# A change to a kernel

A Trainium2 kernel in raw Bass. Each change is traced through the code before it is run; then its result is given, and at the end why.

## The inputs

From the reference program:

~~~python
D_MODEL = 1024
BATCH = 1
SEQ = 256
DEPTH = 2
GRID_W = 64
Q_BLOCK = 128
HEAD_DIM = 64
ROPE_THETA = 10000.0
EPS = 1e-6
NEG_INF = -1e30
A_HEADS = 8
A_KV_HEADS = 2
B_HEADS = 8
B_BRANCHES = ((128, 1), (512, 4), (2048, 16))
NUM_BUCKETS = 32
REL_MAX_DISTANCE = 1024
C_HEADS = 16
C_Q_RANK = 256
C_KV_RANK = 128
C_NOPE_DIM = 64
C_ROPE_DIM = 32
C_V_DIM = 64
D_FF = 4 * D_MODEL
A_Q_W = A_HEADS * HEAD_DIM
A_KV_W = A_KV_HEADS * HEAD_DIM
B_W = B_HEADS * HEAD_DIM
AB_IN_W = A_Q_W + 2 * A_KV_W + 3 * B_W
AB_OUT_IN = A_Q_W + B_W
C_DOWN_W = C_Q_RANK + C_KV_RANK + C_ROPE_DIM
C_QK_DIM = C_NOPE_DIM + C_ROPE_DIM
C_OUT_IN = C_HEADS * C_V_DIM
N_EVEN = (DEPTH + 1) // 2
N_ODD = DEPTH // 2
N_MIXERS = 4
RMS_EPS = 1e-6
D_FF_2 = ((8 * D_MODEL // 3 + 255) // 256) * 256
DA_HEAD_DIM = 64
DA_HEADS = D_MODEL // (2 * DA_HEAD_DIM)
DA_QBLOCK = 128
RT_HEADS = 4
RT_KEY_DIM = D_MODEL // RT_HEADS
RT_VAL_DIM = 2 * RT_KEY_DIM
RT_CHUNK = 128
SG_WIDTH = 3 * D_MODEL
SG_GROUPS = 8
def setup_inputs(seed=0):
    out = dict(first_inputs(seed))
    for name, value in second_inputs(seed + 1).items():
        if name != "x":
            out[name + "_2"] = value
    return out
def setup_inputs(seed=0):
    import zlib
    import numpy as np
    out = dict(_drawn_inputs(seed))
    spreads = {}
    factors = {'norm_mix_g': 4.603,
     'a_q_norm_g': 8.0,
     'a_k_norm_g': 8.0,
     'c_q_norm_g': 8.0,
     'c_kv_norm_g': 4.633,
     'ffn1_norm_2': 3.913,
     'ffn2_norm_2': 5.488,
     'da_q_gain_2': 7.313,
     'da_k_gain_2': 7.709,
     'da_subln_2': 10.739,
     'rt_subln_2': 58.045}
    for name, (base, spread) in spreads.items():
        noise = np.random.default_rng([zlib.crc32(name.encode()), seed]).standard_normal(out[name].shape)
        drawn = base * np.exp(spread * noise) if base else spread * noise
        out[name] = __import__('jax').numpy.asarray(drawn.astype(out[name].dtype))
    for name, factor in factors.items():
        out[name] = (out[name] * factor).astype(out[name].dtype)
    return out
~~~

## The kernel

This version passes the check below. Parts that the changes do not touch are left out, as marked.

~~~python
from contextlib import ExitStack
import math
import numpy as np
import concourse.bass as bass
from concourse import mybir
F32 = mybir.dt.float32
F32R = mybir.dt.float32r
BF16 = mybir.dt.bfloat16
ALU = mybir.AluOpType
ACT = mybir.ActivationFunctionType
AX_X = mybir.AxisListType.X
P = 128
T = 256
TB = T // P
# ... lines 15 to 90 left out
def program(nc, weights, x, gains, columns, consts, rel_bias, lam, rope_gain, scratch, out):
    with ExitStack() as ctx:
# ... lines 93 to 139 left out
        ups = ctx.enter_context(nc.psum_tensor("ups", [P, 4, 512], F32))
        up = [ups[:, k, :] for k in range(4)]
        accs = ctx.enter_context(nc.psum_tensor("accs", [P, 4, 512], F32))
# ... lines 143 to 165 left out
        def S(name):
            if name not in SEMS:
                SEMS[name] = sem(name)
            return SEMS[name]
        def W(part, n, k, lo, hi, width=IN_W):
            return part[:, n % SPLIT, k * width + lo:k * width + hi]
        def first_high(act, part):
# ... lines 173 to 177 left out
            nc.scalar.copy(whi[:, 0, half], raw[:, 0, half]).then_inc(S("first_half") if part == 0 else hi_ready, 1)
# ... lines 179 to 186 left out
        def split_high(act, m, i=None):
# ... lines 188 to 190 left out
            nc.scalar.copy(whi[:, m % SPLIT, :], raw[:, m % RAW, :]).then_inc(hi_ready, 1)
# ... lines 192 to 200 left out
        def project_features(n, bank, blocks=(0, 1)):
# ... lines 202 to 220 left out
        def project_tokens(n, bank, lo=0, hi=IN_W, blocks=range(TB)):
# ... lines 222 to 260 left out
        def stay_warm(count):
            for _ in range(count):
                nc.tensor.matmul(up[3][:, :], zero[:, 0:P], zero[:, :], start=True, stop=True)
        def first_tokens(pe, n, q, bank):
            def part(t, first, low):
                for k in range(first, first + 4):
                    dst = bank[:, t * T:(t + 1) * T]
                    if low:
# ... lines 269 to 275 left out
                return mm if low else None
# ... lines 277 to 337 left out
        def first_wide(pe, n, q):
            def part(first, low):
                for j in range(2):
                    bank = accs[:, j, 0:T]
                    for k in range(first, first + 4):
                        if low:
# ... lines 344 to 350 left out
                return mm if low else None
# ... lines 352 to 364 left out
        def in_banks(second):
            return up[2 * second], up[2 * second + 1]
# ... lines 367 to 376 left out
        def turn_part(pe, q, b):
# ... lines 378 to 382 left out
            for c in range(4):
                f = (b // 2) * D + (4 * (b % 2) + c) * P
                mm = nc.tensor.transpose(up[b][:, c * P:(c + 1) * P], rows[:, f:f + P], ident)
# ... lines 386 to 404 left out
        def take_high(act, q, parts):
            for b in parts:
# ... lines 407 to 409 left out
                nc.scalar.copy(xh[:, c:c + 4, t * P:(t + 1) * P],
                               up[b][:, :].rearrange("p (c n) -> p c n", c=4)).then_inc(xh_ready, 1)
        def first_side(act, parts):
            for b in parts:
                t, c0 = b // 2, 4 * (b % 2)
                act.wait_ge(turned, b + 1)
                for c in range(4):
                    ins = nc.scalar.activation(xh[:, c0 + c, t * P:(t + 1) * P], up[b][:, c * P:(c + 1) * P],
                                               ACT.Copy, scale=first_cols[:, c0 + c:c0 + c + 1])
                ins.then_inc(xh_ready, 1)
        def first_rest(dve, parts):
            for b in parts:
                t, c0 = b // 2, 4 * (b % 2)
                dve.wait_ge(xh_ready, b + 1)
                for c in range(4):
                    side = xh[:, c0 + c, t * P:(t + 1) * P].bitcast(F32)
                    ins = nc.vector.scalar_tensor_tensor(xl[:, c0 + c, t * P:(t + 1) * P], up[b][:, c * P:(c + 1) * P],
# ... lines 427 to 481 left out
        def half_bias(dve, s):
            dve.wait_ge(sum_ready, tick(s, 1))
            nc.vector.tensor_scalar(half_sum[:, :], ssq[:, 1:2], 1.0 / D, EPS, ALU.mult, ALU.add
                                    ).then_inc(half_ready, 1)
        def raw_stats(dve, s):
            half_bias(dve, s)
            dve.wait_ge(sum_ready, tick(s, 2))
            nc.vector.tensor_scalar(mean_eps[:, s % 2, 0:1], ssq[:, 0:1], 1.0 / D, EPS, ALU.mult, ALU.add
                                    ).then_inc(half_ready, 1)
            dve.wait_ge(half_ready, STATS[s] + 2)
            nc.vector.scalar_tensor_tensor(mean_eps[:, s % 2, 1:2], ssq[:, 2:3], 1.0 / D, half_sum[:, :],
                                           ALU.mult, ALU.add).then_inc(half_ready, 1)
        def final_stats(dve):
# ... lines 495 to 500 left out
            nc.vector.scalar_tensor_tensor(half_sum[:, :], final_ssq[:, 1:2], 1.0 / D, final_eps[:, 1:2],
                                           ALU.mult, ALU.add).then_inc(half_ready, 1)
            nc.vector.scalar_tensor_tensor(mean_eps[:, second, 0:1], final_ssq[:, 0:1], 1.0 / D, final_eps[:, 0:1],
                                           ALU.mult, ALU.add).then_inc(half_ready, 1)
            dve.wait_ge(half_ready, STATS[FINAL_Q + 1] + 2)
            nc.vector.scalar_tensor_tensor(mean_eps[:, second, 1:2], final_ssq[:, 2:3], 1.0 / D, half_sum[:, :],
                                           ALU.mult, ALU.add).then_inc(half_ready, 1)
# ... lines 508 to 517 left out
        def take_low(dve, q, parts):
            for b in parts:
# ... lines 520 to 522 left out
                nc.vector.tensor_tensor(xl[:, c:c + 4, t * P:(t + 1) * P],
                                        up[b][:, :].rearrange("p (c n) -> p c n", c=4),
# ... lines 525 to 568 left out
        def add_piece(dve, u, p, n, factor):
# ... lines 570 to 582 left out
            nc.vector.scalar_tensor_tensor(
                h[:, t, lo:hi], accs[:, 2 * t + lo // 512:2 * t + hi // 512, :].rearrange("p a n -> p (a n)"),
                factor, h[:, t, lo:hi], ALU.mult, ALU.add).then_inc(h_ready, 1)
# ... lines 586 to 595 left out
        row_scale = sub_o[:, 0:T]
# ... lines 597 to 638 left out
        def spread_rows(pe, name):
# ... lines 640 to 643 left out
            mm.then_inc(S("row_spread"), 1)
# ... lines 645 to 663 left out
        def feed_scalar(act, name, kind, s, i, per):
# ... lines 665 to 675 left out
            if kind == "mlp":
                act.wait_ge(slab_used, after(n + 1, i, RAW))
                nc.scalar.copy(flat2(slot), first_parts if begin else sum_parts(g == 1)[1]).then_inc(S("feed_side"), 1)
            elif j == 0:
                act.wait_ge(slab_used, after(n + 1, i, RAW))
                nc.scalar.copy(flat2(slot), first_parts if begin else sum_parts(0)[1]).then_inc(S("feed_side"), 1)
            else:
# ... lines 683 to 685 left out
                nc.scalar.copy(flat2(side), sum_parts(1)[1]).then_inc(S("feed_side"), 1)
            if j == (kind != "mlp"):
                act.wait_ge(S("feed_hidden"), after(FED[name] + g + 1, i, per))
                nc.scalar.copy(hidh[:, g % per, :, :].rearrange("p a n -> p (a n)"), slot
                               ).then_inc(S("feed_hidden_high"), 1)
        def feed_vector(dve, name, kind, s, i, per):
# ... lines 692 to 702 left out
            def whole(part, second):
                if begin:
                    dve.sem_inc(S("feed_sum"), 1)
                else:
                    nc.vector.tensor_tensor(flat2(part), sum_parts(second)[0], flat2(part), ALU.add
# ... lines 708 to 714 left out
            else:
                dve.wait_ge(S("feed_side"), after(SIDES[name] + 2 * g + j + 1, i, 2 * per))
                whole(slot if j == 0 else side, j)
                if j == 0:
                    if begin:
                        dve.wait_ge(S("row_spread"), ROWS[name] + 1)
                        nc.vector.tensor_copy(row_scale, accs[:, 0, 0:T]).then_inc(S("row_root"), 1)
                        dve.wait_ge(S("row_root"), ROWS[name] + 1)
                    dve.wait_ge(S("feed_sum"), after(SUMS[name] + 3 * g + 1, i, 3 * per))
                    nc.vector.tensor_tensor(flat2(slot), flat2(slot),
                                            row_scale.unsqueeze(1).broadcast_to([P, 2, T]), ALU.mult
# ... lines 726 to 740 left out
        va = big[:, 13 * T:14 * T].rearrange("p (t n) -> p t n", t=TB)
# ... lines 742 to 758 left out
        roped_tok = big[:, 36 * T:38 * T]
        cross_tok = big[:, 38 * T:40 * T]
# ... lines 761 to 775 left out
        def head_bank(u):
            return up[u % 2]
        turn_bank, value_bank = up[2], up[3]
# ... lines 779 to 784 left out
        def ab_tensor(pe):
# ... lines 786 to 804 left out
            def turn_kind(i):
                kind = KINDS[i]
                pe.wait_ge(S("ab_roped"), i + 1)
                if i >= 1:
                    pe.wait_ge(S("ab_taken"), i)
                tok = tok_view(roped_tok, kind)
# ... lines 811 to 834 left out
            def turn(u):
                pe.wait_ge(S("att_probs"), TB * (u + 1))
# ... lines 837 to 843 left out
            def values(c):
# ... lines 845 to 851 left out
                for kb in range(TB):
                    for m in range(2):
                        v = (va[:, kb, 64 * m:64 * m + 64] if c < A_PAIRS
# ... lines 855 to 865 left out
            for t in range(TB):
                mm = spread(up[2][:, t * P:(t + 1) * P], rstd[:, t:t + 1])
            mm.then_inc(S("row_spread"), 1)
# ... lines 869 to 876 left out
            pe.wait_ge(S("row_root"), 1)
# ... lines 878 to 887 left out
            scores(6)
            turn(11)
            pe.wait_ge(lo_ready, n_abo + 1)
            pe.wait_ge(S("ab_plain"), 4)
            pe.wait_ge(S("ab_v"), 3)
            pe.wait_ge(S("att_o_low"), 2)
            out_piece(0, blocks=(0,))
            values(5)
            out_piece(0, blocks=(1,)).then_inc(slab_used, 1)
            turn(12)
            scores(7)
            turn(13)
            pe.wait_ge(lo_ready, n_abo + 2)
            pe.wait_ge(S("att_o_low"), 4)
            out_piece(1, blocks=(0,))
            values(6)
            turn(14)
            out_piece(1, blocks=(1,), halves=(0,))
            turn(15)
            out_piece(1, blocks=(1,), halves=(1,)).then_inc(slab_used, 1)
            values(7)
            pe.wait_ge(S("att_o_low"), 6)
            last_slabs(pe, n_abo + 2, ab_features(2), ab_features(3), 1,
                       ready=lambda: pe.wait_ge(S("att_o_low"), 8))
        def ab_scalar(act):
            def high(s):
                split_high(act, n_ab + s)
            def square(i):
                kind = KINDS[i]
                act.wait_ge(slab_used, n_ab + i + 1)
                if i >= 1:
                    act.wait_ge(S("ab_sums"), i)
                nc.scalar.activation(tok_view(square_tok, kind), kind_bank(kind), ACT.Square).then_inc(S("ab_sq"), 1)
            def root(i):
                act.wait_ge(S("ab_sums"), i + 1)
                act.wait_ge(S("scale_ready"), SCALES.index("ab_eps") + 1)
                g = GROUPS[KINDS[i]]
                for t in range(TB):
                    ins = nc.scalar.activation(std8[:, i % 2, g * t:g * t + g], sums8[:, i % 2, g * t:g * t + g],
                                               ACT.Sqrt, bias=eps_ab[:, t:t + 1], scale=1.0 / HD)
                ins.then_inc(S("ab_std"), 1)
            def take(i):
                act.wait_ge(S("ab_turned"), i + 1)
                dst = ka[:, 0, :] if i == 0 else qa[:, 2 * i - 2:2 * i, :].rearrange("p c n -> p (c n)")
                nc.scalar.copy(dst, accs[:, 3, 0:T if i == 0 else 2 * T]).then_inc(S("ab_taken"), 1)
            def v_copy(s, dst, lo):
                act.wait_ge(slab_used, n_ab + s + 1)
                act.wait_ge(rstd_ready, ROOTS[0] + 1)
                for t in range(TB):
                    ins = nc.scalar.activation(dst[:, t, :], ab_bank(s)[:, t * T + lo:(t + 1) * T], ACT.Copy,
                                               scale=rstd[:, t:t + 1])
                ins.then_inc(S("ab_v"), 1)
            def exps(u):
                act.wait_ge(S("att_neg_max"), u + 1)
                if 4 <= u < A_HEADS:
                    act.wait_ge(S("att_turned"), u - 3)
                for b in range(TB):
                    dst = prob4[:, u % 4, b * T:(b + 1) * T]
                    src = dst if u >= A_HEADS else head_bank(u)[:, b * T:(b + 1) * T]
                    nc.scalar.activation(dst, src, ACT.Exp, bias=nmx[:, u % 4, b:b + 1], scale=HD ** -0.5,
                                         accum_out=den[:, u % 4, b:b + 1]).then_inc(S("att_exp"), 1)
            def turned_copy(u):
                act.wait_ge(S("att_turned"), u + 1)
                if u >= 2:
                    act.wait_ge(S("att_o"), u - 1)
                nc.scalar.copy(hid[:, u % 2, :], turn_bank[:, :]).then_inc(S("att_turned_copy"), 1)
# ... lines 954 to 965 stand in the diff
            take(0)
            square(2)
            take(1)
# ... lines 969 to 974 stand in the diff
            for c in range(1, 8):
                if c == 3:
                    v_copy(5, vb[:, :, 0:IN_W], 0)
                if c == 6:
                    v_copy(8, vb[:, :, IN_W:2 * IN_W], 0)
                turned_copy(2 * c - 1)
                exps(2 * c)
                exps(2 * c + 1)
                o_high(c - 1)
                if c == 1:
                    take(2)
                if c == 7:
                    turned_copy(2 * c)
                high(5 + c)
                if c < 7:
                    turned_copy(2 * c)
            turned_copy(15)
            o_high(7)
            high(13)
        def ab_vector(dve):
            def low(s):
                split_low(dve, n_ab + s)
            def sums(i):
                kind = KINDS[i]
                dve.wait_ge(S("ab_sq"), i + 1)
                g = GROUPS[kind]
                nc.vector.tensor_reduce(sums8[:, i % 2, 0:TB * g],
                                        square_tok[:, 0:TB * g * HD].rearrange("p (g n) -> p g n", n=HD),
                                        AX_X, ALU.add).then_inc(S("ab_sums"), 1)
            def normed(i):
                kind = KINDS[i]
                g = GROUPS[kind]
                dve.wait_ge(S("ab_std"), i + 1)
                nc.vector.reciprocal(rstd8[:, i % 2, 0:TB * g], std8[:, i % 2, 0:TB * g]).then_inc(S("ab_rstd"), 1)
                dve.wait_ge(S("ab_rstd"), i + 1)
                unit = by_head(tok_view(unit_tok, kind))
                scale = rstd8[:, i % 2, 0:TB * g].rearrange("p (t h) -> p t h", t=TB).unsqueeze(3).broadcast_to(
                    [P, TB, g, HD])
                nc.vector.tensor_tensor(unit, by_head(kind_bank(kind)), scale, ALU.mult).then_inc(S("ab_normed"), 1)
            def roped(i):
                normed(i)
                kind = KINDS[i]
                g = GROUPS[kind]
                w = g * HD
                unit, cross, dst = (by_head(tok_view(tile, kind)) for tile in (unit_tok, cross_tok, roped_tok))
                dve.wait_ge(S("ab_normed"), i + 1)
                if i >= 1:
                    dve.wait_ge(S("ab_turned"), i)
                at = 2 * (kind == "k")
                cos, sin = (rope_tab[:, at + k, :, :].unsqueeze(2).broadcast_to([P, TB, g, HD]) for k in range(2))
                nc.vector.tensor_tensor(dst, unit, cos, ALU.mult).then_inc(S("ab_turns"), 1)
                h2 = HD // 2
                for lo in (0, h2):
                    nc.vector.tensor_tensor(cross[:, :, :, lo:lo + h2], unit[:, :, :, h2 - lo:HD - lo],
                                            sin[:, :, :, lo:lo + h2], ALU.mult).then_inc(S("ab_turns"), 1)
                dve.wait_ge(S("ab_turns"), 3 * (i + 1))
                flat, flat_cross = roped_tok[:, 0:TB * w], cross_tok[:, 0:TB * w]
                nc.vector.tensor_tensor(flat, flat, flat_cross, ALU.add).then_inc(S("ab_roped"), 1)
            def plain(i):
                s = (3, 4, 6, 7)[i]
                at = 2 * (i >= 2)
                dst = (qb, kb_)[i % 2][:, at:at + 2, :]
                dve.wait_ge(slab_used, n_ab + s + 1)
                nc.vector.tensor_tensor(dst, ab_bank(s).rearrange("p (c n) -> p c n", c=2),
                                        row_scale.unsqueeze(1).broadcast_to([P, 2, T]), ALU.mult
                                        ).then_inc(S("ab_plain"), 1)
            def front(u):
                dve.wait_ge(S("att_scores"), u + 1)
                if u < A_HEADS:
                    nc.vector.tensor_reduce(mx[:, u % 4, :], head_bank(u).rearrange("p (b n) -> p b n", b=TB), AX_X,
                                            ALU.max).then_inc(S("att_max"), 1)
                    dve.wait_ge(S("att_max"), u + 1)
                else:
                    i = u - A_HEADS
                    if i == 0:
                        dve.wait_ge(S("rel_read"), 16)
                    dve.wait_ge(S("att_turned"), u - 3)
                    for b in range(TB):
                        nc.vector.tensor_tensor_reduce(
                            prob4[:, u % 4, b * T:(b + 1) * T], head_bank(u)[:, b * T:(b + 1) * T],
                            toep[:, i, (1 - b) * P:(1 - b) * P + T], 1.0, -3.0e38, ALU.add, ALU.max,
                            mx[:, u % 4, b:b + 1]).then_inc(S("att_biased"), 1)
                    dve.wait_ge(S("att_biased"), TB * (i + 1))
                nc.vector.tensor_scalar(nmx[:, u % 4, :], mx[:, u % 4, :], -(HD ** -0.5), None,
                                        ALU.mult).then_inc(S("att_neg_max"), 1)
            def back(u):
                dve.wait_ge(S("att_exp"), TB * (u + 1))
                nc.vector.reciprocal(rden[:, u % 4, :], den[:, u % 4, :]).then_inc(S("att_rden"), 1)
                dve.wait_ge(S("att_rden"), u + 1)
                for b in range(TB):
                    pb = prob4[:, u % 4, b * T:(b + 1) * T]
                    nc.vector.tensor_scalar(pb, pb, rden[:, u % 4, b:b + 1], None,
                                            ALU.mult).then_inc(S("att_probs"), 1)
            def o_low(c):
# ... lines 1069 to 1100 stand in the diff
                if c in (1, 2, 4, 5):
                    plain((1, 2, 4, 5).index(c))
                back(2 * c)
                o_low(c - 1)
                back(2 * c + 1)
                low(5 + c)
            o_low(7)
        def table_tensor(pe):
            pe.wait_ge(S("rel_loaded"), 48)
            nc.tensor.matmul(up[3][:, :], rel_sb[:, :], hot_sb[:, :], start=True,
                             stop=True).then_inc(S("rel_table"), 1)
        def table_vector(dve):
            dve.wait_ge(S("rel_table"), 1)
            nc.vector.scalar_tensor_tensor(tab_sb[:, :], up[3][:, :], 8.0, cnt_sb[:, :],
                                           ALU.mult, ALU.add).then_inc(S("rel_sum"), 1)
        rel_sb = sb("rel_sb", [NB, P])
        hot_sb = sub_rstd[0:NB, :]
        cnt_sb = sub_o[:, :]
        tab_sb = sub_rstd[:, :]
        COPIES = P // B_HEADS
        n_c = FIRST["c_in"]
        n_co = FIRST["c_out"]
        C_BASE = A_HEADS + B_HEADS
        cqh, cql, ckh, ckl = hidh[:, 0, :, :], hidl[:, 0, :, :], hidh[:, 1, 0, :], hidl[:, 1, 0, :]
        cq_tok = xn[:, 0:2 * T]
        ckv_tok = xn[:, 2 * T:4 * T].rearrange("p (t n) -> p t n", t=TB)
        c_junk = xn[:, 4 * T:5 * T]
        kr_rows = xn[:, 6 * T:7 * T]
        q_ropes = hid[:, 2, :]
        scale_c = sb("scale_c", [P, TB])
        c_sums = sb("c_sums", [P, 2, TB])
        def c_tensor(pe):
            def down_turn(dst, tok):
                for c in range(2):
                    for t in range(TB):
                        mm = nc.tensor.transpose(dst[:, c * T + t * P:c * T + (t + 1) * P],
                                                 tok[:, t * T + c * P:t * T + (c + 1) * P], ident)
                return mm
            def queries(s, w, bank):
                for m in range(2):
                    j = 2 * w + m
                    for k in range(2):
                        mm = three(bank[:, m * T:(m + 1) * T],
                                   W(whi, n_c + s, k, j * P, (j + 1) * P, 768),
                                   W(wlo, n_c + s, k, j * P, (j + 1) * P, 768),
                                   cqh[:, k, :], cql[:, k, :], k == 0, k == 1)
                return mm
            def keys(w, bank):
                n = n_c + 3
                for m in range(2):
                    j = 2 * w + m
                    mm = three(bank[:, m * T:(m + 1) * T], whi[:, n % SPLIT, j * P:(j + 1) * P],
                               wlo[:, n % SPLIT, j * P:(j + 1) * P], ckh, ckl, True, True)
                return mm
            def vals(t, hf, bank):
                n = n_c + 3
                sl = slice(1024 + hf * 512, 1536 + hf * 512)
                return three(bank, ckh[:, t * P:(t + 1) * P], ckl[:, t * P:(t + 1) * P],
                             whi[:, n % SPLIT, sl], wlo[:, n % SPLIT, sl], True, True)
            def query_turn(s, bank):
                pe.wait_ge(S("c_taken"), (1, 7)[s])
                nc.tensor.matmul(bank, rotc, q_ropes, start=True, stop=True).then_inc(S("c_qrot"), 1)
            def scores(c):
                if c >= 1:
                    pe.wait_ge(S("att_exp"), TB * (C_BASE + 2 * c))
                for b in range(TB):
                    for m in range(2):
# ... lines 1168 to 1175 left out
            def turn(u):
                pe.wait_ge(S("att_probs"), TB * (C_BASE + u + 1))
# ... lines 1178 to 1199 left out
            down_turn(up[0], cq_tok).then_inc(S("c_turned"), 1)
# ... lines 1201 to 1206 left out
            down_turn(up[1], xn[:, 2 * T:4 * T]).then_inc(S("c_turned"), 1)
            queries(2, 1, accs[:, 0, :]).then_inc(slab_used, 1)
            pe.wait_ge(S("c_kr"), 1)
            nc.tensor.matmul(up[3][:, 0:T], rotc, kr_rows, start=True, stop=True).then_inc(S("c_krot"), 1)
            query_turn(0, up[2])
# ... lines 1212 to 1291 left out
        def c_scalar(act):
            def gained(dst, src, column):
                return nc.scalar.activation(dst, src, ACT.Copy, scale=cols[:, column:column + 1])
            def root(i):
                act.wait_ge(S("c_sq"), i + 1)
                for t in range(TB):
                    ins = nc.scalar.activation(std8[:, i, t:t + 1], c_sums[:, i, t:t + 1], ACT.Sqrt,
                                               bias=eps_ab[:, t:t + 1], scale=1.0 / (C_RANK if i else P))
                ins.then_inc(S("c_std"), 1)
            def ropes(bank):
                nc.scalar.copy(q_ropes, bank).then_inc(S("c_taken"), 1)
            def heads(dst, first, bank):
                nc.scalar.copy(dst[:, first:first + 2, :], bank.rearrange("p (c n) -> p c n", c=2)
# ... lines 1305 to 1313 left out
            def turned_copy(u):
                act.wait_ge(S("att_turned"), C_BASE + u + 1)
                act.wait_ge(S("att_o"), C_BASE + u - 1)
                nc.scalar.copy(hid[:, u % 2, :], turn_bank[:, :]).then_inc(S("att_turned_copy"), 1)
            def o_high(c):
                act.wait_ge(S("att_o"), C_BASE + 2 * c + 2)
                nc.scalar.copy(xh[:, c, :], value_bank[:, 0:T]).then_inc(S("att_o_high"), 1)
# ... lines 1321 to 1323 left out
            nc.scalar.copy(cq_tok, accs[:, 0, :]).then_inc(S("c_down"), 1)
            split_high(act, n_c + 3)
            act.wait_ge(S("c_turned"), 1)
            for c in range(2):
                ins = gained(cqh[:, c, :], up[0][:, c * T:(c + 1) * T], G_CQ + c)
# ... lines 1329 to 1335 left out
            root(0)
# ... lines 1337 to 1344 left out
            nc.scalar.copy(kr_rows, up[1][:, T:2 * T]).then_inc(S("c_kr"), 1)
            gained(ckh, up[1][:, 0:T], G_CKV).then_inc(S("c_xh"), 1)
            root(1)
# ... lines 1348 to 1408 left out
        def c_vector(dve):
            def query_rope(s, bank):
# ... lines 1411 to 1418 left out
                nc.vector.tensor_tensor(qr_c[:, 2 * s:2 * s + 2, :], q_cos, cross, ALU.add
                                        ).then_inc(S("c_qrope"), 1)
            def v_copy(t, hf, bank):
                nc.vector.tensor_copy(vc[:, t, hf * 512:hf * 512 + 512], bank).then_inc(S("c_v"), 1)
# ... lines 1423 to 1429 left out
            def back(u):
# ... lines 1431 to 1433 left out
                for b in range(TB):
                    pb = prob4[:, u % 4, b * T:(b + 1) * T]
                    nc.vector.tensor_scalar(pb, pb, rden[:, u % 4, b:b + 1], None,
                                            ALU.mult).then_inc(S("att_probs"), 1)
# ... lines 1438 to 1447 left out
            for c in range(2):
                ins = nc.vector.scalar_tensor_tensor(cql[:, c, :], up[0][:, c * T:(c + 1) * T],
# ... lines 1450 to 1463 left out
            nc.vector.scalar_tensor_tensor(ckl, up[1][:, 0:T], cols[:, G_CKV:G_CKV + 1], ckh.bitcast(F32),
                                           ALU.mult, ALU.subtract).then_inc(S("c_xl"), 1)
            dve.wait_ge(S("c_krot"), 1)
            nc.vector.tensor_tensor(sub_o[:, T:2 * T], up[3][:, 0:T], sinC, ALU.mult).then_inc(S("c_kmul"), 1)
            dve.wait_ge(S("c_kmul"), 1)
            dve.wait_ge(S("c_cos"), 2)
            nc.vector.tensor_tensor(kr_c, kr_cos, sub_o[:, T:2 * T], ALU.add).then_inc(S("c_krope"), 1)
            query_rope(0, up[2])
# ... lines 1472 to 1478 left out
            v_copy(0, 0, accs[:, 2, :])
# ... lines 1480 to 1482 left out
            v_copy(1, 0, accs[:, 3, :])
# ... lines 1484 to 1492 left out
            v_copy(0, 1, accs[:, 2, :])
# ... lines 1494 to 1511 left out
            v_copy(1, 1, accs[:, 3, :])
# ... lines 1513 to 1546 left out
        score_banks = (up[0], up[1])
        o_bank = up[3]
        qk_bank = {"q": accs[:, 2, :], "k": up[1][:, :]}
        def prob_bank(u):
            return up[2] if u < DA_HEADS - 1 else up[1]
        def o_turned_bank(r):
            return up[2] if r < PAIRS - 1 else up[0]
# ... lines 1554 to 1700 left out
        def da_scalar(act):
            def high(s):
                split_high(act, n_d + s)
            def v_copy(p):
                act.wait_ge(slab_used, n_d + 3 * p + 3)
                if p >= 2:
                    act.wait_ge(S("d_values"), 2 * (p - 1))
                act.wait_ge(rstd_ready, ROOTS[6] + 1)
                for t in range(TB):
                    ins = nc.scalar.activation(vd[:, p % 2, t, :], v_bank[:, t * T:(t + 1) * T], ACT.Copy,
                                               scale=rstd[:, t:t + 1])
                ins.then_inc(S("d_v"), 1)
# ... lines 1713 to 1720 left out
            def root(p, t):
                act.wait_ge(S("d_sums"), 2 * p + t + 1)
                act.wait_ge(S("scale_ready"), SCALES.index("eps") + 1)
                nc.scalar.activation(std8[:, t, :], ssum8[:, t, :], ACT.Sqrt, bias=eps_raw[:, t:t + 1],
                                     scale=1.0 / HD).then_inc(S("d_std"), 1)
# ... lines 1726 to 1738 left out
            def prob_copy(u):
# ... lines 1740 to 1742 left out
                nc.scalar.copy(turned_prob[:, u % 2, :], prob_bank(u)[:, 0:CAUSAL]).then_inc(S("d_prob_taken"), 1)
# ... lines 1744 to 1753 left out
            high(2)
            raw_root_scalar(act, 6)
            high(3)
            square(0, 0)
            square(0, 1)
            root(0, 0)
            root(0, 1)
            high(4)
            take("q", 0)
            take("k", 0)
            for p in range(1, PAIRS):
# ... lines 1765 to 1767 left out
                v_copy(p - 1)
# ... lines 1769 to 1774 left out
                high(s + 2)
# ... lines 1776 to 1781 left out
                high(s + 3)
                square(p, 1)
                root(p, 0)
                root(p, 1)
                high(s + 4)
# ... lines 1787 to 1790 left out
            v_copy(3)
# ... lines 1792 to 1794 left out
            high(14)
            o_high(2)
            exps(7)
            high(15)
# ... lines 1799 to 1804 left out
            high(16)
        def da_vector(dve):
            def low(s):
                split_low(dve, n_d + s)
            def sums(p, t):
                dve.wait_ge(S("d_sq"), 2 * p + t + 1)
                nc.vector.tensor_reduce(ssum8[:, t, :], sq_tok[:, t, :].rearrange("p (g n) -> p g n", n=HD),
                                        AX_X, ALU.add).then_inc(S("d_sums"), 1)
# ... lines 1813 to 1822 left out
            def biased(u):
# ... lines 1824 to 1826 left out
                for m in range(2):
                    dve.wait_ge(S("d_scores"), 2 * u + m + 1)
                    for b in range(TB):
                        nc.vector.tensor_tensor_reduce(
                            probd[:, u % 2, m, span(b)], score_banks[m][:, span(b)], slope_dist[:, u % 2, span(b)],
                            1.0, -3.0e38, ALU.add, ALU.max, mx[:, 2 * (u % 2) + m, b:b + 1]
# ... lines 1833 to 1837 left out
            def combined(u):
# ... lines 1839 to 1847 left out
                for b in range(TB):
                    first = probd[:, u % 2, 0, span(b)]
                    nc.vector.scalar_tensor_tensor(first, probd[:, u % 2, 1, span(b)], rlam[:, u % 2, b:b + 1],
                                                   first, ALU.mult, ALU.add).then_inc(S("d_probs"), 1)
            def o_mean(r):
                dve.wait_ge(S("d_o_sq"), r + 1)
                nc.vector.tensor_reduce(osum[:, :], oq_tok.rearrange("p (g n) -> p g n", n=P), AX_X, ALU.add
# ... lines 1855 to 1857 left out
                nc.vector.scalar_tensor_tensor(omean[:, :], osum[:, :], 1.0 / P,
                                               oeps[:, r % 2, :, :].rearrange("p t h -> p (t h)"),
                                               ALU.mult, ALU.add).then_inc(S("d_o_mean"), 1)
# ... lines 1861 to 1870 left out
            def o_low(r):
                dve.wait_ge(S("d_o_high"), r + 1)
                high = o_high_of(r).rearrange("p c n -> p (c n)")
                nc.vector.scalar_tensor_tensor(o_low_of(r).rearrange("p c n -> p (c n)"),
                                               o_turned_bank(r)[:, :], ls[:, 4:5], high.bitcast(F32),
                                               ALU.mult, ALU.subtract).then_inc(S("d_o_low"), 1)
            low(2)
# ... lines 1878 to 1882 left out
            low(3)
            sums(0, 0)
            sums(0, 1)
            normed(0, 0)
            normed(0, 1)
            low(4)
            for p in range(1, PAIRS):
# ... lines 1890 to 1901 left out
                low(s + 2)
                combined(u + 1)
                sums(p, 0)
                sums(p, 1)
                normed(p, 0)
                normed(p, 1)
                low(s + 3)
                low(s + 4)
# ... lines 1910 to 1916 left out
            low(14)
            low(15)
# ... lines 1919 to 1924 left out
        def lambda_sums(dve):
            dve.wait_ge(lam_loaded, 16)
            for k in range(2):
                nc.vector.tensor_tensor_reduce(sub_rstd[:, k * HD:(k + 1) * HD], lamb[:, 2 * k * HD:(2 * k + 1) * HD],
                                               lamb[:, (2 * k + 1) * HD:(2 * k + 2) * HD], 1.0, 0.0,
                                               ALU.mult, ALU.add, ls[:, k:k + 1]).then_inc(S("lam_sums"), 1)
            nc.vector.tensor_scalar(ls[:, 4:5], cols[:, G_SUB:G_SUB + 1], 1.0 - LAM_INIT, None,
                                    ALU.mult).then_inc(S("lam_step"), 1)
        def lambda_vector(dve):
# ... lines 1934 to 1936 left out
            nc.vector.tensor_scalar(ls[:, 3:4], ls[:, 5:6], -LAM_INIT, None, ALU.add).then_inc(S("lam_step"), 1)
# ... lines 1938 to 1963 left out
        def pair_bank(p):
            return up[1] if p < 3 or p % 2 else up[0]
        def rt_tensor(pe):
# ... lines 1967 to 2004 left out
            def scores(u):
# ... lines 2006 to 2008 left out
                for kb in range(TB):
                    for c in range(2):
                        mm = nc.tensor.matmul(up[0][:, kb * T + kb * P:(kb + 1) * T],
# ... lines 2012 to 2014 left out
            def values(u):
# ... lines 2016 to 2019 left out
                for t in range(TB):
                    for kb in range(t + 1):
                        at = kb * T + t * P
                        mm = nc.tensor.matmul(up[2 + t], att_rt[:, u % 2, at:at + P], v_rt[:, u % 2, kb, :],
# ... lines 2024 to 2062 left out
        def rt_scalar(act):
            def stats(u):
                act.wait_ge(S("r_values"), u + 1)
                for t in range(TB):
                    ins = nc.scalar.activation(rt_junk[:, t, :], up[2 + t], ACT.Square, accum_out=rt_sums[:, t:t + 1])
# ... lines 2068 to 2095 left out
            for m in range(RT_HEADS * RT_SLABS):
# ... lines 2097 to 2102 left out
                if j in (2, 3):
# ... lines 2104 to 2106 left out
                    nc.scalar.copy(side_view((q_rt, k_rt)[j - 2]), pair_sides(j)[1]).then_inc(S("rt_copied"), 1)
# ... lines 2108 to 2118 left out
        def rt_vector(dve):
            def decayed(u):
# ... lines 2121 to 2123 left out
                for sl in (slice(0, T), slice(T + P, 2 * T)):
                    ins = nc.vector.tensor_tensor(att_rt[:, u % 2, sl], up[0][:, sl], decay[:, u, sl], ALU.mult)
                ins.then_inc(S("r_decayed"), 1)
            def gated(u):
# ... lines 2128 to 2131 left out
                for t in range(TB):
                    ins = nc.vector.scalar_tensor_tensor(on_rt[:, u, t, :], up[2 + t], rstd8[:, 0, t:t + 1],
# ... lines 2134 to 2149 left out
            for m in range(RT_HEADS * RT_SLABS):
# ... lines 2151 to 2158 left out
                    for t in range(TB):
                        ins = nc.vector.tensor_scalar(v_rt[:, u % 2, t, :], pair_of(0)[t], rt_square[:, t:t + 1],
                                                      None, ALU.mult)
                    ins.then_inc(S("rt_v"), 1)
                if j in (2, 3):
                    added = side_view((q_rt, k_rt)[j - 2])
                    dve.wait_ge(S("rt_copied"), 2 * u + j - 1)
                    nc.vector.tensor_tensor(added, pair_sides(j)[0], added, ALU.add).then_inc(S("rt_added"), 1)
                if j == 4:
                    decayed(u)
                if m in (8, 9, 14):
                    low_pair((8, 9, 14).index(m))
            gated(RT_HEADS - 1)
            for s in range(5):
                split_low(dve, n_ro + s + 2)
                low_pair(s + 3)
            split_low(dve, n_ro + 7)
        def features(c):
            return (lambda k: xh[:, c + k, :]), (lambda k: xl[:, c + k, :])
        block = ctx.enter_context(nc.Block())
        @block.sync
        def _(sp):
            sp.dma_start(h[:, 0, :], x[0, 0:P, :]).then_inc(x_loaded[0], 16)
            sp.dma_start(raw[:, 0, 0:SLAB // 2], weights[0][:, 0:SLAB // 2]).then_inc(S("first_half"), 16)
            sp.dma_start(h[:, 1, :], x[0, P:T, :]).then_inc(x_loaded[1], 16)
            sp.dma_start(raw[:, 0, SLAB // 2:SLAB], weights[0][:, SLAB // 2:SLAB]).then_inc(raw_loaded[0], 16)
            for n in range(1, RAW):
                sp.dma_start(raw[:, n, :], weights[n]).then_inc(raw_loaded[n], 16)
            turns = SLABS // RAW - 1
            with sp.Fori(0, turns) as i:
                for j in range(RAW):
                    sp.wait_ge(lo_ready, i * RAW + (j + 1))
                    sp.dma_start(raw[:, j, :], weights[bass.ds(i * RAW + (RAW + j), 1), :, :].rearrange(
                        "a p n -> p (a n)")).then_inc(raw_loaded[j], 16)
            for n in range((turns + 1) * RAW, SLABS):
                sp.wait_ge(lo_ready, n - RAW + 1)
                sp.dma_start(raw[:, n % RAW, :], weights[n]).then_inc(raw_loaded[n % RAW], 16)
            END_PIECES = PIECES[0:2] + ((1, 512, 768), (1, 768, D))
            for p, (t, lo, hi) in enumerate(END_PIECES):
                sp.wait_ge(h_ready, tick(11, 0) + p)
                sp.dma_start(out[0, t * P:(t + 1) * P, lo:hi], h[:, t, lo:hi]).then_inc(out_stored, 16)
            sp.wait_ge(out_stored, 16 * len(END_PIECES))
        @block.gpsimd
        def _(pool):
            nc.gpsimd.memset(zero[:, :], 0.0).then_inc(filled, 1)
            nc.gpsimd.memset(eps[:, :], EPS).then_inc(filled, 1)
            pool.wait_ge(x_loaded[0], 16)
            pool.dma_start(rope_rows[:, :], rope_gain.broadcast_to([P, 4 * HD])).then_inc(S("rope_rows"), 16)
            pool.wait_ge(x_loaded[1], 16)
            pool.dma_start(rel_sb[:, :].rearrange("p (c h) -> p c h", h=B_HEADS),
                           rel_bias.unsqueeze(1).broadcast_to([NB, COPIES, B_HEADS])).then_inc(S("rel_loaded"), 16)
            pool.dma_start(hot_sb, consts[0:NB, C_HOT:C_HOT + REL]).then_inc(S("rel_loaded"), 16)
            pool.dma_start(cnt_sb, consts[:, C_CNT:C_CNT + REL]).then_inc(S("rel_loaded"), 16)
            pool.wait_ge(S("rope_rows"), 16)
            pool.wait_ge(S("rope_loaded"), 16)
            for k in range(4):
                nc.gpsimd.tensor_tensor(
                    rope_tab[:, k, :, :], rope_angle[:, k % 2, :, :],
                    rope_rows[:, k * HD:(k + 1) * HD].unsqueeze(1).broadcast_to([P, TB, HD]), ALU.mult
                ).then_inc(S("rope_ready"), 1)
            pool.dma_start(cols[:, :], columns[:, 0:G_ALL]).then_inc(cols_loaded, 16)
            pool.dma_start(lamb[:, :], lam.broadcast_to([P, 4 * HD])).then_inc(lam_loaded, 16)
            pool.wait_ge(S("rel_sum"), 1)
            spread_to = bass.AP(scratch.tensor, 0, [[REL, P], [COPIES * B_HEADS * REL, B_HEADS], [1, REL]])
            pool.dma_start(spread_to, tab_sb.unsqueeze(1).broadcast_to([P, B_HEADS, REL])).then_inc(S("rel_stored"), 16)
            unit, cross, dst = (by_head(tok_view(tile, "q1")) for tile in (unit_tok, cross_tok, roped_tok))
            cos, sin = (rope_tab[:, k, :, :].unsqueeze(2).broadcast_to([P, TB, 4, HD]) for k in range(2))
# ... lines 2226 to 2232 stand in the diff
                                        sin[:, :, :, lo:lo + HD // 2], ALU.mult).then_inc(S("rope_ready"), 1)
            pool.wait_ge(S("rope_ready"), 7)
            pool.wait_ge(S("rel_stored"), 16)
            diagonals = bass.AP(scratch.tensor, P - 1, [[B_HEADS * REL - 1, P], [REL, B_HEADS], [1, WIN]])
            pool.dma_start(toep, diagonals).then_inc(S("rel_read"), 16)
            for q in range(1, 10):
                pool.wait_ge(xn_ready, 3 * q)
                s = q if q < FINAL_Q else q + 1
                pool.dma_start(gain[:, :], gains[s:s + 1, :].broadcast_to([P, D])).then_inc(gain_loaded, 16)
                if q == 2:
                    c_pool(pool)
                if q == FINAL_Q:
                    pool.wait_ge(S("feed_hidden_low"), FED["mlp1"] + 1)
                    pool.dma_start(final_gain, gains[4:5, :].broadcast_to([P, D])).then_inc(S("final_gain"), 16)
                    pool.wait_ge(S("final_gain"), 16)
                    pool.wait_ge(gain_loaded, 16 * q)
                    nc.gpsimd.tensor_tensor(gain[:, :], gain[:, :], final_gain, ALU.mult
                                            ).then_inc(S("gains_joined"), 1)
                    pool.wait_ge(xn_ready, 3 * q + 2)
                    nc.gpsimd.tensor_tensor(h_gained[:, 0, :], h[:, 0, :], final_gain, ALU.mult
                                            ).then_inc(S("final_first"), 1)
                    pool.wait_ge(S("final_first"), 1)
                    pool.wait_ge(S("final_second"), 2)
                    pool.wait_ge(S("final_rstd"), 1)
                    pool.wait_ge(xn_ready, 3 * q + 3)
                    pool.wait_ge(sum_ready, tick(FINAL_Q, 2))
                    for t, lo, hi in PIECES:
                        nc.gpsimd.tensor_scalar(h[:, t, lo:hi], h_gained[:, t, lo:hi], final_rstd[:, t:t + 1], None,
                                                ALU.mult).then_inc(h_ready, 1)
                if q == 5:
                    pool.wait_ge(tabs_loaded, 32)
                    for u in range(DA_HEADS):
                        if u >= 2:
                            pool.wait_ge(S("d_biased"), 4 * (u - 1))
                        nc.gpsimd.tensor_scalar(slope_dist[:, u % 2, :], dist, 8.0 * 2.0 ** (-8.0 * (u + 1) / DA_HEADS),
                                                None, ALU.mult).then_inc(S("d_slope"), 1)
                if q == 6:
                    pool.wait_ge(S("d_slope"), DA_HEADS)
                    pool.dma_start(tabs[:, :], consts[:, C_DEC:C_ALL]).then_inc(S("decay_loaded"), 16)
        @block.scalar
        def _(act):
            act.dma_start(first_in[:, :], columns[:, G_ALL:G_ALL + KC + P]).then_inc(mats_loaded, 16)
            act.wait_ge(filled, 2)
            bring_table(ACT.Sqrt)
            act.wait_ge(x_loaded[0], 16)
            act.dma_start(tabs[:, 0:T], consts[:, C_TAB:C_TAB + T]).then_inc(S("rope_loaded"), 16)
            raw_scalar(act, 0, 0, FIRST["ab_in"])
            act.dma_start(tabs[:, 2 * T:C_DEC - C_TAB], consts[:, C_TAB + 2 * T:C_DEC]).then_inc(tabs_loaded, 16)
            act.dma_start(mats[:, :], consts[:, P:5 * P]).then_inc(tabs_loaded, 16)
            ab_scalar(act)
            norm_scalar(act, 1, 1, FIRST["mlp0"])
            run_feed(act, "mlp0", "mlp", feed_scalar)
            norm_scalar(act, 2, 2, FIRST["c_in"])
            c_scalar(act)
            norm_scalar(act, 3, 3, FIRST["mlp1"])
            run_feed(act, "mlp1", "mlp", feed_scalar)
            norm_scalar(act, FINAL_Q, FINAL_Q, FIRST["swi0"])
            run_feed(act, "swi0", "swi", feed_scalar)
            norm_scalar(act, 5, 6, FIRST["da_in"])
            da_scalar(act)
            norm_scalar(act, 6, 7, FIRST["swi1"])
            run_feed(act, "swi1", "swi", feed_scalar)
            norm_scalar(act, 7, 8, FIRST["swi2"])
            run_feed(act, "swi2", "swi", feed_scalar)
            norm_scalar(act, 8, 9, FIRST["rt_in"])
            rt_scalar(act)
            norm_scalar(act, 9, 10, FIRST["swi3"])
            run_feed(act, "swi3", "swi", feed_scalar)
        @block.vector
        def _(dve):
# ... lines 2303 to 2326 left out
            for k, lo in enumerate((512, 768)):
                if k == 0:
                    dve.wait_ge(slab_used, SLABS)
                nc.vector.scalar_tensor_tensor(h[:, 1, lo:lo + 256], accs[:, 3, lo - 512:lo - 256],
                                               scale_out[:, SCALED[9] % 2, 1:2],
                                               h[:, 1, lo:lo + 256], ALU.mult, ALU.add).then_inc(h_ready, 1)
# ... lines 2333 to 2489 left out
~~~

## The check

Each version is built for the chip and then run in the instruction-level simulator with its race detector on. The run must end, and the outputs must be finite and agree with the reference within bounds. A version can fail by a data race, a semaphore race, a deadlock, NaN or inf, wrong values, a read of memory that it has not written, or a refusal by the build. The simulator fills memory that was never written with NaN and refuses most reads of bytes that still belong to an earlier tile.

## Change 1, to the kernel above

~~~diff
--- before.py
+++ after.py
@@ -954,12 +954,12 @@
             def o_high(c):
                 act.wait_ge(S("att_o"), 2 * c + 2)
                 nc.scalar.copy(ab_high(c), value_bank[:, 0:T]).then_inc(S("att_o_high"), 1)
-            high(2)
             raw_root_scalar(act, 0)
             square(0)
-            high(3)
+            high(2)
             v_copy(0, va, P)
             root(0)
+            high(3)
             square(1)
             high(4)
             root(1)
@@ -969,6 +969,9 @@
             high(5)
             root(2)
             bring_table(ACT.Exp)
+            act.wait_ge(S("row_spread"), 1)
+            act.wait_ge(S("rel_sum"), 1)
+            nc.scalar.copy(row_scale, up[2][:, 0:T]).then_inc(S("row_root"), 1)
             exps(0)
             exps(1)
             turned_copy(0)
@@ -1069,32 +1072,29 @@
                 dve.wait_ge(S("att_o_high"), c + 1)
                 nc.vector.tensor_tensor(ab_low(c), value_bank[:, 0:T], ab_high(c).bitcast(F32),
                                         ALU.subtract).then_inc(S("att_o_low"), 1)
-            low(2)
             raw_root(dve, 0)
             dve.wait_ge(half_ready, STATS[0] + 3)
             nc.vector.tensor_scalar(eps_ab[:, :], mean_eps[:, 0, :], EPS, None, ALU.mult
                                     ).then_inc(S("scale_ready"), 1)
             sums(0)
+            low(2)
             dve.wait_ge(S("rope_ready"), 4)
             roped(0)
             sums(1)
             low(3)
             roped(1)
+            low(4)
+            sums(2)
             dve.wait_ge(S("rel_loaded"), 48)
             table_vector(dve)
-            dve.wait_ge(S("rel_sum"), 1)
-            dve.wait_ge(S("row_spread"), 1)
-            nc.vector.tensor_copy(row_scale, up[2][:, 0:T]).then_inc(S("row_root"), 1)
-            low(4)
-            sums(2)
             normed(2)
             front(0)
             front(1)
+            dve.wait_ge(S("rope_ready"), 7)
+            nc.vector.tensor_tensor(roped_tok, roped_tok, cross_tok, ALU.add).then_inc(S("ab_roped"), 1)
             back(0)
             back(1)
             low(5)
-            dve.wait_ge(S("rope_ready"), 7)
-            nc.vector.tensor_tensor(roped_tok, roped_tok, cross_tok, ALU.add).then_inc(S("ab_roped"), 1)
             for c in range(1, 8):
                 front(2 * c)
                 front(2 * c + 1)
@@ -2226,7 +2226,6 @@
             pool.wait_ge(S("rope_ready"), 4)
             pool.wait_ge(S("ab_normed"), 3)
             pool.wait_ge(S("ab_turned"), 2)
-            pool.wait_ge(S("att_probs"), 2 * TB)
             nc.gpsimd.tensor_tensor(dst, unit, cos, ALU.mult).then_inc(S("rope_ready"), 1)
             for lo in (0, HD // 2):
                 nc.gpsimd.tensor_tensor(cross[:, :, :, lo:lo + HD // 2], unit[:, :, :, HD // 2 - lo:HD - lo],
~~~

### Trace

1. The hunks in order.
   - Scalar front: `high(2)` moves behind `square(0)`, and `high(3)` behind `root(0)`.
   - Scalar after `bring_table(ACT.Exp)`: waits on `row_spread` and `rel_sum`, then a copy of `up[2][:, 0:T]` (128 × 256 fp32) into `row_scale`, with `row_root` +1.
   - Vector: `low(2)` moves behind `sums(0)`. `low(4)` and `sums(2)` move ahead of `table_vector`. The `row_scale` copy and its two waits go. The `roped_tok` add with its `rope_ready` 7 wait moves ahead of `back(0)`.
   - Pool: the wait `att_probs` >= 4 goes.

2. Does the front deadlock? `square(0)` waits `slab_used` n_ab+1, which is slab 0, and `high(2)` concerns a later slab. Scalar now runs square(0), high(2), v_copy(0), root(0), high(3). Vector runs raw_root, eps_ab, sums(0), low(2), roped(0). `sums(0)` needs `ab_sq` 1, issued before high(2). `root(0)` needs `ab_sums` 1 and `scale_ready`, both ahead of low(2). `low(2)` needs high(2), ahead of root(0). The two queues admit an order. Calls for slabs 2, 3, 4 keep their sequence on both engines, so the `hi_ready` and `lo_ready` counts keep their meaning.

3. Middle trips. `low(3)` follows sums(1); sums(1) needs square(1), which is behind high(3). `roped(1)` needs root(1), behind high(4), and `ab_turned` 1. Then `low(4)` finds its high part done. `sums(2)` needs square(2), behind take(0) and slab 2's `slab_used` n_ab+3. Slab 2's high and low parts come earlier. Vector no longer does the table before sums(2); the tensor lines that might demand `rel_sum` before slab 2 are left out.

4. Can the new scalar waits cycle? `rel_sum` comes from table_vector, which follows sums(2); sums(2) needs square(2), earlier than root(2) on the scalar queue. Table_vector itself needs `rel_table` and `rel_loaded` 48, neither awaiting `row_root` in the printed lines. `normed(2)` comes after it and needs root(2), which is earlier than the copy. `front(0)` needs scores, and exps(0) follows the copy. The tensor queue has `pe.wait_ge(S("row_root"), 1)`, ahead of `scores(6)`; what stands just before and after it is left out. If slab 3 stood behind it and high(5) needed slab 3, there would be a cycle; `SPLIT` and the order there are not printed, so no such finding can be made.

5. Are the copy's operands safe? `cnt_sb = sub_o[:, :]` overlaps `row_scale = sub_o[:, 0:T]`. The last reader of cnt_sb is table_vector, which raises `rel_sum` on completion, and scalar waits for it. The pool's spreading DMA reads `tab_sb`, which is sub_rstd, so it is disjoint. `up[2]` holds the spread rows, closed by `row_spread`. Its next printed writer is turn(0) through `turn_bank`, which waits `att_probs` 2; those come from exps, behind the copy, and tensor also waits `row_root`. ScalarE may read PSUM, and the Trainium skill's activation page says copy is filler in every table set, so Exp's table stays good.

6. Vector lost its own write of row_scale; who orders `plain(0)` now? Its explicit wait is only `slab_used`. Before it, vector runs front(2), waiting `att_scores` 3. Scores for head 2 reuse up[0] after exps(0), and the tensor queue's `row_root` wait precedes the later score work as far as printed. Back(0) also waits `att_exp` 2, raised by exps that scalar starts after the copy; the Trainium skill's PSUM page calls that queue strict FIFO. The probabilities behind turn(0) and values carry the same chain. Closed through `row_root`, with the exact place of scores(1) unseen.

7. Increment count of `row_root`: one removed, one added, still 1 before `ROWS` offsets apply.

8. Pool without `att_probs`: it writes roped_tok and cross_tok, and reads unit_tok and rope_tab. `ab_turned` 2 means turn_kind(1) has read roped_tok, and turn_kind(1) waited `ab_roped` 2, raised by the add that reads cross_tok. `ab_normed` 3 covers unit_tok. Nothing printed makes prob data overlap big[36T:40T].

9. The early add waits `rope_ready` 7, that is 4 + 3 products. Pool needs rel_sum, ab_normed 3 and ab_turned 2, all ahead of the add. With the old wait this would cycle with back(0); its removal opens it. `ab_roped` reaches 3 earlier, and turn_kind(2) still waits `ab_taken` 2.

10. Table read of up[3] is later. Its next printed overwriter, values(0), needs probabilities from back, behind table_vector; warm-up placement is left out.

11. No fault follows from the printed lines. The riskiest new access is the scalar write of row_scale over cnt_sb, read by plain; `act.wait_ge(S("rel_sum"), 1)` closes the overwrite and the tensor's `row_root` wait the reads. The residue is an unseen tensor order that could deadlock. The forecast is a pass.

Verdict before the run: it passes the check (chance of passing: 77 in 100).

### Result

The version passed the check. It also gave the right result on a Trainium2 chip.

## Why change 1 passed

A near version failed with a data race:

~~~text
PsumBankConflict: PSUM bank conflict (core 0): DVE READ(accs) and the earlier Activation READ(accs) both use PSUM bank 4, partitions 0-31, and nothing orders them: the earlier instruction is Activation instruction #34 and engine DVE is only synchronized with Activation instructions through #32.
Prior Instruction I-285 : ACT Activation out=[dt.float32@big_set+3456:[[10240, 128], [1, 128]]] in=[dt.float32@accs_set+384:[[2048, 128], [1, 128]], 0, dt.float32@rstd_set+1:[[2, 128], [1, 1]], 0] func=ActivationFunctionType.Copy  update:S[ab_v]++1
[cut]
~~~

From that version to this one:

~~~diff
--- before.py
+++ after.py
@@ -958,6 +958,6 @@
             square(0)
             high(2)
+            v_copy(0, va, P)
             root(0)
-            v_copy(0, va, P)
             high(3)
             square(1)
~~~

The tight place is the PSUM bank that slab 0 left behind. `v_copy(0, va, P)` reads it on the Scalar engine, and `normed(0)` reads the same bank on the Vector engine through `by_head(kind_bank(kind))`. The Trainium skill's PSUM page counts two engines on one bank and quadrant as a collision, reads against reads included.

The only wait there on the Scalar engine is `dve.wait_ge(S("ab_std"), i + 1)`, met by the last activation of `root(0)`. The skill says ScalarE is strict FIFO. With `v_copy(0, va, P)` ahead of `root(0)`, `ab_std` 1 therefore also covers the copy's reads. The change moves `high(2)` and `high(3)` but keeps that pair in order.

The near version put `root(0)` first. Its message has Vector synchronized only through Activation #32, likely the last activation of `root(0)`, and the earlier reader is #34. That instruction writes `big_set+3456`, which is 13 × 256 + 128, and reads `accs_set+384`, which is 256 + 128. It raises `ab_v`, so it is the t = 1 activation of `v_copy(0, va, P)`. The Vector reader is not named; likely it is the multiply in `normed(0)`.

The moved `row_scale` copy holds too: `rel_sum` orders the write, and `back(0)`'s `att_exp` wait orders the later read.

The trace in hindsight. The forecast was right. Steps 5, 6 and 9 close the moved copy, its readers and the earlier add; their counts (`rope_ready` 4 + 3, `att_probs` 2, `att_exp` 2) hold. Step 2 lists "v_copy(0), root(0)" in order but tests it only for deadlock: the shared bank of `v_copy(0, va, P)` and `normed(0)` was not examined, so the tightest place was missed, and step 11 named another. Steps 4, 6 and 10 rested on left-out tensor lines. The run settles their doubts: no cycle at `row_root`, no early read of `row_scale`, no overwrite of `up[3]`.

To carry over. When activations are reordered around one that signals another engine, list which PSUM reads the signal covers by queue order, and check that none of them moved behind it while the waiting engine reads the same bank.
